# A change to a kernel

A Trainium2 kernel in raw Bass. Each change is traced through the code before it is run; then its result is given, and at the end why.

## The inputs

From the reference program:

~~~python
D_MODEL = 1024
BATCH = 1
SEQ = 512
DEPTH = 2
DEC_BATCH = 8
DEC_SEQ = 8
PAST_LEN = 4096
PAGE_SIZE = 128
HEAD_DIM = 64
HG_HEADS = 4
HG_DK = 64
HG_DV = 64
ATT_HEADS = 6
GLA_HEADS = 6
GLA_DK = 32
GLA_DV = 64
GLA_GATE_RANK = 16
GLA_TAU = 16.0
MIX_WIDTH = HG_HEADS * HG_DV + ATT_HEADS * HEAD_DIM + GLA_HEADS * GLA_DV
D_FF = 4 * D_MODEL
D_PLE = 256
ROPE_THETA = 500000.0
ROT_FRACTION = 4
DILATED_PATTERNS = ((128, 1), (512, 4), (2048, 16))
MAX_WINDOW = 2048
QUERY_BLOCK = 128
RECUR_CHUNK = 64
EPS = 1e-6
IN_SPLITS = (HG_HEADS * HG_DK, HG_HEADS * HG_DK, HG_HEADS * HG_DV, HG_HEADS * HG_DV,
             ATT_HEADS * HEAD_DIM, ATT_HEADS * HEAD_DIM, ATT_HEADS * HEAD_DIM,
             GLA_HEADS * GLA_DK, GLA_HEADS * GLA_DK, GLA_HEADS * GLA_DV, GLA_GATE_RANK, GLA_HEADS * GLA_DV)
D_IN = sum(IN_SPLITS)
kernel_name = 'hybrid_hgrn2_dilated_gla_decode_step'
_drawn_inputs = setup_inputs
def setup_inputs(seed: int = 0) -> dict:
    key = jax.random.key(seed)
    ks = jax.random.split(key, 24)
    f32 = jnp.float32
    win = min(MAX_WINDOW, PAST_LEN)
    def nrm(k, shape, scale):
        return jax.random.normal(k, shape, f32) * scale
    def gain(k, n):
        return 1.0 + 0.1 * jax.random.normal(k, (DEPTH, n), f32)
    return {
        'x_prompt': nrm(ks[0], (BATCH, SEQ, D_MODEL), 1.0),
        'x_sample': nrm(ks[1], (DEC_BATCH, DEC_SEQ, D_MODEL), 1.0),
        'state_hgrn': nrm(ks[2], (DEPTH, DEC_BATCH, HG_HEADS, HG_DK, HG_DV), 0.5),
        'state_gla': nrm(ks[3], (DEPTH, DEC_BATCH, GLA_HEADS, GLA_DK, GLA_DV), 0.5),
        'cache_k': nrm(ks[4], (DEPTH, DEC_BATCH, win, ATT_HEADS, HEAD_DIM), 1.0),
        'cache_v': nrm(ks[5], (DEPTH, DEC_BATCH, win, ATT_HEADS, HEAD_DIM), 1.0),
        'p_prompt': nrm(ks[6], (DEPTH, BATCH, SEQ, D_PLE), 1.0),
        'p_sample': nrm(ks[7], (DEPTH, DEC_BATCH, DEC_SEQ, D_PLE), 1.0),
        'norm_pre_mix': gain(ks[8], D_MODEL),
        'w_in': nrm(ks[9], (DEPTH, D_MODEL, D_IN), D_MODEL ** -0.5),
        'hgrn_lb': nrm(ks[10], (DEPTH, HG_HEADS * HG_DK), 0.5),
        'hgrn_norm': gain(ks[11], HG_HEADS * HG_DV),
        'attn_norm': gain(ks[12], ATT_HEADS * HEAD_DIM),
        'gla_w_gate2': nrm(ks[13], (DEPTH, GLA_GATE_RANK, GLA_HEADS * GLA_DK), GLA_GATE_RANK ** -0.5),
        'gla_b_gate': nrm(ks[14], (DEPTH, GLA_HEADS * GLA_DK), 0.1),
        'gla_norm': gain(ks[15], GLA_HEADS * GLA_DV),
        'w_out': nrm(ks[16], (DEPTH, MIX_WIDTH, D_MODEL), MIX_WIDTH ** -0.5),
        'norm_post_mix': gain(ks[17], D_MODEL),
        'norm_pre_mlp': gain(ks[18], D_MODEL),
        'w_up': nrm(ks[19], (DEPTH, D_MODEL, D_FF), D_MODEL ** -0.5),
        'w_down': nrm(ks[20], (DEPTH, D_FF, D_MODEL), D_FF ** -0.5),
        'norm_post_mlp': gain(ks[21], D_MODEL),
        'w_ple_gate': nrm(ks[22], (DEPTH, D_MODEL, D_MODEL), D_MODEL ** -0.5),
        'w_ple': nrm(ks[23], (DEPTH, D_PLE, D_MODEL), D_PLE ** -0.5),
    }
def setup_inputs(seed=0):
    import zlib
    import numpy as np
    out = dict(_drawn_inputs(seed))
    spreads = {}
    factors = {}
    for name, (base, spread) in spreads.items():
        noise = np.random.default_rng([zlib.crc32(name.encode()), seed]).standard_normal(out[name].shape)
        drawn = base * np.exp(spread * noise) if base else spread * noise
        out[name] = __import__('jax').numpy.asarray(drawn.astype(out[name].dtype))
    for name, factor in factors.items():
        out[name] = (out[name] * factor).astype(out[name].dtype)
    return out
~~~

## The kernel

This version passes the check below. Parts that the changes do not touch are left out, as marked.

~~~python
import math
from contextlib import ExitStack
import numpy as np
import concourse.bass as bass
from concourse import mybir
from concourse.alu_op_type import AluOpType as ALU
F32 = mybir.dt.float32
F32R = mybir.dt.float32r
U32 = mybir.dt.uint32
ACT = mybir.ActivationFunctionType
AX_X = mybir.AxisListType.X
P = 128
D_MODEL, DEPTH = 1024, 2
SEQ, DEC_BATCH, DEC_SEQ = 512, 8, 8
NEW = DEC_BATCH * DEC_SEQ
T = SEQ + NEW
HALF = T // 2
KT = D_MODEL // P
D_FF = 4 * D_MODEL
FT = D_FF // P
# ... lines 21 to 32 left out
ROWS = 96
# ... lines 34 to 38 left out
R_OUT = R_IN2 + len(IN2)
R_PLE = R_OUT + KT
R_UP = R_PLE + 2
R_GATE = R_UP + 2 * FT
UNITS = R_GATE + KT
CHUNKS = FT // KT
RAW = 4
SPLITS = 3
SPLIT = list(range(R_PLE)) + list(range(R_UP, UNITS))
HEADS = 10
HEAD_AT = [(0, 0, 64), (0, 64, 64), (1, 0, 64), (1, 64, 64)] + \
          [(2, 32 * j, 32) for j in range(4)] + [(3, 0, 32), (3, 32, 32)]
GROUPS = [(0, 2), (1, 3), (4, 8), (5, 9), (6,), (7,)]
SLOT = {h: i for i, h in enumerate([h for g in GROUPS for h in g])}
FIRST_SLOT = [sum(len(g) for g in GROUPS[:i]) for i in range(len(GROUPS))]
LEVELS = [0, 1, 2, 4, 8, 16, 32]
SMALL = [l for l, h in enumerate(LEVELS) if 2 * h <= DEC_SEQ]
# ... lines 56 to 67 stand in the diff
XORDER = [0, 1, 5, 6, 7, 2, 3, 4]
EARLY, AHEAD = 5, 2
def slot_of(r):
    return r % RAW
def former(r):
    return max((q for q in range(r) if slot_of(q) == slot_of(r)), default=None)
def loads(r):
    return sum(slot_of(q) == slot_of(r) for q in range(RAW, r + 1))
# ... lines 76 to 85 left out
C_EPS = C_SCALE + 1
C_END = C_EPS + 1
W_PRE, W_MIX, W_MLP, W_DOWN, W_O = 0, 8, 16, 24, 32
# ... lines 89 to 92 left out
W_END = W_G2 + 2 * P
# ... lines 94 to 145 left out
        self.eng, self.sem, self.n = eng, sem, 0
# ... lines 147 to 154 left out
def build(nc, x_t, consts, params, w_first, p_t, s0_in, w_units, ck, cv,
          y_out, kp_out, kn_out, vp_out, vn_out, ck_out, cv_out, sp_out, ss_out):
    with ExitStack() as ctx:
        def sb(name, cols):
            return ctx.enter_context(nc.sbuf_tensor(name, [P, cols], F32))
        sems = []
        def sem(name):
            sems.append(ctx.enter_context(nc.semaphore(name)))
            return sems[-1]
# ... lines 164 to 172 left out
        par = sb("par", W_END)
        ebl_sb = sb("ebl", 4 * 16)
        small = sb("small", 64)
        H = h_sb[:, :].rearrange("p (k t) -> p k t", k=KT)
        X = x_sb[:, :].rearrange("p (k t) -> p k t", k=KT)
# ... lines 178 to 182 left out
        EPS_C = con[:, C_EPS:C_EPS + 1]
        NMAX, SUM, REC = small[:, 0:4], small[:, 4:8], small[:, 8:12]
        NMAXS, SUMS, RECS = small[:, 12:15], small[:, 15:16], small[:, 16:18]
        LB, OMLB, LBT = small[:, 20:22], small[:, 22:24], small[:, 24:32]
        pair = [ctx.enter_context(nc.psum_tensor(f"pair{i}", [P, 2, 512], F32)) for i in range(4)]
        bank = [pair[i // 2][:, i % 2] for i in range(8)]
        def home(name):
            return pair[2 if name in APART else Q[name] % 2]
# ... lines 191 to 199 left out
        x_hi, x_split, u_sq, u_hi, u_split = (sem(n) for n in ("x_hi", "x_split", "u_sq", "u_hi", "u_split"))
# ... lines 201 to 204 left out
        lin_mm, lin_ev = sem("lin_mm"), sem("lin_ev")
        act_steps, dve_steps, pool_steps = sem("act_steps"), sem("dve_steps"), sem("pool_steps")
        sq_pre, acc_pre, xn_ready, rs_ready = sem("sq_pre"), sem("acc_pre"), sem("xn_ready"), sem("rs_ready")
        acc_ready = sem("acc_ready")
# ... lines 209 to 223 left out
        pt_mm, pt_ev = sem("pt_mm"), sem("pt_ev")
        k_landed, v_landed = [[sem(f"{n}_landed{i}") for i in range(2)] for n in "kv"]
        ss_mm, ss_max, ss_exp, ss_p = sem("ss_mm"), sem("ss_max"), sem("ss_exp"), sem("ss_p")
        sp_mm, sp_ev, so_mm, os_ev, st_mm, so_ev = (sem(n) for n in ("sp_mm", "sp_ev", "so_mm", "os_ev", "st_mm", "so_ev"))
        so_mm_h, so_read, rso_ready, pv_mm, pv_ev = (sem(n) for n in ("so_mm_h", "so_read", "rso_ready", "pv_mm", "pv_ev"))
        sqa, att_ready = sem("sqa"), sem("att_ready")
# ... lines 230 to 235 stand in the diff
        assert last - first + 1 == len(sems)
        def used_up(r):
            if r < R_V:
                return lin_mm, Q[IN1[r]] + 1
            if r < R_IN2:
                return v_used, r - R_V + 1
            if r < R_OUT:
                return lin_mm, Q[IN2[r - R_IN2]] + 1
            if r < R_PLE:
                return lin_mm, Q[f"out{r - R_OUT}"] + 1
            if r < R_UP:
                return side_mm, D[f"ple{4 * (r - R_PLE) + 3}"] + 1
            if r < R_GATE:
                c, j = divmod(r - R_UP, 2 * KT)
                return (lin_mm, Q[f"up{c * KT + j}"] + 1) if j < KT else (side_mm, D[f"down{c}{j - KT}"] + 1)
            return lin_mm, Q[f"gate{r - R_GATE}"] + 1
        def freed(r):
            return (w_split, SPLIT.index(r) + 1) if r in SPLIT else used_up(r)
# ... lines 254 to 270 left out
        with nc.Block() as block:
            @block.sync
            def _(sp):
                sp.dma_start(h_sb[:, :], x_t).then_inc(s_x, 16)
                sp.dma_start(con[:, :], consts).then_inc(s_con, 16)
                sp.dma_start(par[:, :], params[0]).then_inc(s_par0, 16)
# ... lines 277 to 280 left out
            def _(act):
                act.wait_ge(s_x, 16)
                for k in range(KT):
                    nc.scalar.activation(X[:, k], H[:, k], ACT.Square).then_inc(s_sq, 1)
            @block.vector
            def _(dve):
                for k in range(1, KT):
# ... lines 288 to 290 left out
                    nc.vector.tensor_tensor(X[:, 0], X[:, 0], X[:, k], ALU.add).then_inc(s_acc, 1)
        with nc.Fori(0, DEPTH) as layer:
# ... lines 293 to 317 left out
            I_OUT = SPLIT.index(R_OUT)
            I_UP = I_OUT + KT
# ... lines 320 to 324 left out
            with nc.Block() as block:
# ... lines 326 to 349 left out
                XH, XL = (v[:, :].rearrange("p (k t) -> p k t", k=KT) for v in (xnh_sb, xnl_sb))
                SUM_PRE = X[:, 0]
                RS = at(9728, T)
# ... lines 353 to 382 left out
                def _(sp):
# ... lines 384 to 401 left out
                    sp.wait_ge(lin_mm, Q[IN2[-1]] + 1)
# ... lines 403 to 431 left out
                def _(pool):
                    pool.wait_ge(lin_mm, 2)
# ... lines 434 to 436 left out
                    for h in range(HEADS):
                        if h == 0:
                            pool.wait_ge(qi_ready, 1)
                            pool.wait_ge(lin_ev, Q["vs1"] + 1)
# ... lines 441 to 443 left out
                        nc.gpsimd.tensor_tensor(
                            vx, V[0:NEW, TT, v_cols(h):v_cols(h) + 64].rearrange("p (a v) -> p a v", a=1).to_broadcast([NEW, DEC_BATCH, 64]),
                            con[0:NEW, C_BATCH:C_BATCH + DEC_BATCH].rearrange("p (b a) -> p b a", a=1).to_broadcast([NEW, DEC_BATCH, 64]),
                            ALU.mult).then_inc(vx_ready, 1)
# ... lines 448 to 451 left out
                    nc.gpsimd.tensor_tensor(GATES[:, 0:2], GATES[:, 0:2], PT_IN, ALU.mult).then_inc(gate_ready, 1)
                    pool.wait_ge(gate_sig, 2)
                    nc.gpsimd.tensor_tensor(GATES[:, 2:5], GATES[:, 2:5], LV[0][:, 0:3], ALU.mult).then_inc(gate_ready, 1)
# ... lines 455 to 466 left out
                def _(pe):
                    def claim(name):
                        q = Q[name]
                        if q >= 2:
                            pe.wait_ge(lin_ev, q - 1)
                        return pair[q % 2]
                    ps = claim("sum_pre")
# ... lines 474 to 476 left out
                    mm.then_inc(lin_mm, 1)
# ... lines 478 to 487 left out
                    pe.wait_ge(w_split, TOGETHER)
                    for s in range(KT + BEHIND[-1]):
                        if s < KT:
                            pe.wait_ge(x_split, s + 1)
                        for u, lag in enumerate(BEHIND):
                            if 0 <= s - lag < KT:
                                mm = steps(home(IN1[u]), w_hi_part(u), w_lo_part(u), s - lag)
                                if s - lag == KT - 1:
                                    mm.then_inc(lin_mm, 1)
                    for i, name in enumerate(IN1):
                        if i < TOGETHER:
                            continue
                        ps = claim(name)
# ... lines 501 to 504 left out
                        mm.then_inc(lin_mm, 1)
                        if name == "hq0":
                            pe.wait_ge(s_par0, 16)
                            pe.wait_ge(lin_ev, Q["gq1"] + 1)
                            for z in range(2):
                                ps = claim(f"z{z}")
# ... lines 511 to 513 left out
                                mm.then_inc(lin_mm, 1)
                    for g in range(2):
                        ps = claim(f"vs{g}")
                        for j in range(4):
                            i = R_V + 4 * g + j
                            pe.wait_ge(w_split, i + 1)
                            for tt in (TT, 0, 1, 2, 3):
# ... lines 521 to 530 left out
                                if tt == TT and j == 3:
                                    mm.then_inc(lin_mm, 1)
                            mm.then_inc(v_used, 1)
                    def project(n, lo=0, hi=6 * KT):
# ... lines 535 to 548 left out
                        if hi == 6 * KT:
                            mm.then_inc(lin_mm, 1)
                    def total(name, lhsT, tiles, ready):
                        ps = claim(name)
                        pe.wait_ge(*ready)
                        for half in range(2):
                            for i, t in enumerate(tiles):
                                mm = nc.tensor.matmul(ps[:, half, 0:HALF], lhsT, t[:, half * HALF:(half + 1) * HALF],
                                                      start=i == 0, stop=i == len(tiles) - 1)
                        mm.then_inc(lin_mm, 1)
# ... lines 559 to 644 left out
                    def partners(i):
                        pe.wait_ge(lin_ev, Q[IN2[5 + i]] + 1)
# ... lines 647 to 846 left out
                    pe.wait_ge(w_split, I_OUT + AHEAD)
                    pe.wait_ge(x_split, KT + EARLY)
# ... lines 849 to 857 left out
                def _(act):
                    st = Steps(act, act_steps)
                    A = nc.scalar.activation
                    def two(ap):
                        return ap.rearrange("p (a t) -> p a t", a=2)
                    def evac(name, dst, func=ACT.Copy, **kw):
                        act.wait_ge(lin_mm, Q[name] + 1)
                        A(two(dst), home(name)[:, :, 0:HALF], func, **kw).then_inc(lin_ev, 1)
                    def leading(dst, src, done):
                        return A(dst, src, ACT.Copy).then_inc(done, 1)
                    def split_w(i):
                        if i < RAW:
                            act.wait_ge(s_w0[i], 16)
                        else:
                            act.wait_ge(w_landed[slot_of(i)], 16 * loads(i))
                        if w_former(i) is not None:
                            act.wait_ge(*used_up(w_former(i)))
                        leading(w_hi_part(i), raw(i), w_hi)
# ... lines 876 to 878 left out
                    act.wait_ge(lin_mm, Q["sum_pre"] + 1)
                    A(two(RS), pair[Q["sum_pre"] % 2][:, :, 0:HALF], ACT.Ln, scale=1.0 / D_MODEL, bias=EPS_C).then_inc(lin_ev, 1)
                    act.wait_ge(lin_ev, Q["sum_pre"] + 1)
                    A(RS, RS, ACT.Exp, scale=-0.5).then_inc(rs_ready, 1)
# ... lines 883 to 886 left out
                    A(LBT[:, 2:6], LBT[:, 2:6], ACT.Exp).then_inc(lb_exp, 1)
# ... lines 888 to 890 left out
                    act.wait_ge(lin_ev, Q["hf1"] + 1)
# ... lines 892 to 902 left out
                    act.wait_ge(lin_ev, Q["z1"] + 1)
# ... lines 904 to 906 left out
                    A(LV[1][:, 2:4], LV[1][:, 2:4], ACT.Ln, bias=1.0).then_inc(z_log, 1)
                    act.wait_ge(f_ready, 1)
                    A(LV[0][:, 0:2], LV[0][:, 0:2], ACT.Ln).then_inc(g_ready, 1)
# ... lines 910 to 916 left out
                    A(LV[1], B, ACT.Exp).then_inc(eb_exp, 1)
                    split_w(11)
                    act.wait_ge(kd_diff, 2)
                    A(LV[0], LV[0], ACT.Exp).then_inc(kd_exp, 1)
                    split_w(12)
                    split_w(13)
                    for g in range(2):
                        act.wait_ge(v_used, 4 * (g + 1))
                        A(V[0:NEW, TT, 512 * g:512 * g + 512], pair[Q[f"vs{g}"] % 2][P - NEW:P, 0, :], ACT.Copy).then_inc(lin_ev, 1)
                        for tt in range(TT):
                            A(V[:, tt, 512 * g:512 * g + 512], bank[4 + tt], ACT.Copy).then_inc(v_ev, 1)
# ... lines 928 to 932 left out
                    def rstd(name, dst, scale):
                        act.wait_ge(lin_mm, Q[name] + 1)
                        A(two(dst), pair[Q[name] % 2][:, :, 0:HALF], ACT.Ln, scale=scale, bias=EPS_C).then_inc(lin_ev, 1)
                        act.wait_ge(lin_ev, Q[name] + 1)
                        A(dst, dst, ACT.Exp, scale=-0.5).then_inc(rs_ready, 1)
                    def kd_turned(tt):
                        m = P if tt < TT else NEW
                        act.wait_ge(kdt_mm, tt + 1)
                        A(KDT[0:m, tt], bank[4 + tt % 2][0:m, :], ACT.Copy).then_inc(kdt_ev, 1)
                    def carried(i):
                        act.wait_ge(in_mm, i + 1)
                        A(OI[:, i, CH:SEQ], bank[4 + i % 2][:, CH:SEQ], ACT.Copy)
                        A(OI[:, i, SEQ:T], bank[4 + i % 2][:, 0:NEW], ACT.Copy).then_inc(in_ev, 1)
                    def decays(l):
                        act.wait_ge(lv_diff, l)
                        v = LV[l % 2] if l in SMALL else LV[l % 2][:, :, 0:SEQ]
                        A(v, v, ACT.Exp).then_inc(lv_exp, 1)
# ... lines 950 to 971 left out
                    act.wait_ge(lin_ev, Q[IN2[4]] + 1)
# ... lines 973 to 975 left out
                    def partner(i):
# ... lines 977 to 981 left out
                        A(two(ROTMP[i % 2]), pair[3][:, :, 0:HALF], ACT.Copy).then_inc(rot_ev, 1)
# ... lines 983 to 993 left out
                    act.wait_ge(lin_mm, Q[IN2[-1]] + 1)
                    for i in range(5):
                        act.wait_ge(o_ready, i + 1)
                        A(SQO[i], X[:, xo[i]], ACT.Square).then_inc(sqo, 1)
                    def ln_o(i):
                        act.wait_ge(so_mm_h, i + 1)
                        A(two(SQO[i]), pair[3][:, :, 0:HALF], ACT.Ln, scale=1.0 / 64, bias=EPS_C).then_inc(so_read, 1)
# ... lines 1001 to 1005 left out
                    def p_turned(i):
                        act.wait_ge(pt_mm, i + 1)
                        A(PTP[i % 2][:, 0:width(i)], bank[6][:, 0:width(i)], ACT.Copy).then_inc(pt_ev, 1)
                    def p_out(c):
                        act.wait_ge(pv_mm, c + 1)
                        act.wait_ge(gate_ready, 6)
                        A(SQA[:, c, 0:SEQ], bank[7][:, :], ACT.Square).then_inc(sqa, 1)
                        A(X[:, 2 + c, 0:SEQ], bank[7][:, :], ACT.Copy).then_inc(pv_ev, 1)
# ... lines 1014 to 1017 left out
                    def s_turned(p):
                        act.wait_ge(sp_mm, p + 1)
                        A(PTB[:, 0:KC].rearrange("p (a k) m -> p a (k m)", a=2), pair[1][:, :, 0:5 * ROWS], ACT.Copy)
                        A(PTB[0:NEW, KC], bank[0][0:NEW, 0:ROWS], ACT.Copy).then_inc(sp_ev, 1)
                    def s_outputs(p):
                        act.wait_ge(so_mm, 2 * p + 2)
                        act.wait_ge(ss_p, p + 1)
                        A(OS[p % 2][0:ROWS, :], bank[3][0:ROWS, 0:256], ACT.Copy,
                          scale=RECS[0:ROWS, p % 2:p % 2 + 1]).then_inc(os_ev, 1)
# ... lines 1027 to 1033 left out
                    for u in range(len(COUPLES)):
# ... lines 1035 to 1046 left out
                        for i in range(2 * u, min(2 * u + 2, 5)):
                            A(SQO[i], SQO[i], ACT.Exp, scale=-0.5).then_inc(rso_ready, 1)
# ... lines 1049 to 1065 left out
                    A(SQA[:, :, SEQ:T], X[:, 2:5, SEQ:T], ACT.Square).then_inc(sqa, 1)
# ... lines 1067 to 1071 left out
                def _(dve):
                    st = Steps(dve, dve_steps)
                    tt_, ts_, stt = nc.vector.tensor_tensor, nc.vector.tensor_scalar, nc.vector.scalar_tensor_tensor
                    def remainder(dst, src, hi, done):
                        return tt_(dst, src, hi.bitcast(F32), ALU.subtract).then_inc(done, 1)
                    def split_w(i):
                        dve.wait_ge(w_hi, i + 1)
                        remainder(w_lo_part(i), raw(i), w_hi_part(i), w_split)
# ... lines 1080 to 1082 left out
                    tt_(LBT[:, 4:6], par[:, W_LB + 2:W_LB + 4], LBT[:, 0:2], ALU.subtract).then_inc(lb_exp, 1)
# ... lines 1084 to 1086 left out
                    dve.wait_ge(rs_ready, 1)
                    for k in range(KT + 1):
                        if k < KT:
                            stt(XN[:, k], H[:, k], par[:, W_PRE + k:W_PRE + k + 1], RS, ALU.mult, ALU.mult).then_inc(xn_ready, 1)
                        if k >= 1:
                            dve.wait_ge(x_hi, k)
# ... lines 1093 to 1104 left out
                    for i in range(2):
                        n = st.mark(ts_(f[:, i], f[:, i], OMLB[:, i:i + 1], LB[:, i:i + 1], ALU.mult, ALU.add))
                    st.after(n)
                    ts_(K4[:, 0:2], f, -1.0, 1.0, ALU.mult, ALU.add).then_inc(f_ready, 1)
# ... lines 1109 to 1111 left out
                    st.step(stt(LV[0][:, 2:4], LV[1][:, 0:2], 0.0, LV[1][:, 2:4], ALU.min, ALU.subtract))
                    st.step(ts_(LV[0][:, 2:4], LV[0][:, 2:4], 1.0 / 16, None, ALU.mult))
                    split_w(8)
                    dve.wait_ge(g_ready, 1)
                    for r in range(4):
                        nc.vector.tensor_tensor_scan(B[:, r], RESET, LV[0][:, r], 0.0, ALU.mult, ALU.add).then_inc(b_ready, 1)
                    split_w(9)
                    dve.wait_ge(b_ready, 4)
                    for s in range(2):
                        shape = [P, 4, NC, CH] if s == 0 else [P, 4, DEC_BATCH, DEC_SEQ]
                        tt_(chunks_of(LV[0], s), last_of(B, s).to_broadcast(shape), chunks_of(B, s),
                            ALU.subtract).then_inc(kd_diff, 1)
# ... lines 1124 to 1127 left out
                    n = st.mark(nc.vector.tensor_copy(EBL[:, :, 8:16], LV[1][:, :, SEQ + DEC_SEQ - 1:T:DEC_SEQ]))
                    dve.wait_ge(kd_exp, 1)
                    dve.wait_ge(lin_ev, Q["gk1"] + 1)
                    tt_(LV[0], LV[0], K4, ALU.mult).then_inc(kd_ready, 1)
                    tt_(QI, Q4, LV[1], ALU.mult).then_inc(qi_ready, 1)
                    for i in range(12, 19):
# ... lines 1134 to 1140 stand in the diff
                            st.step(tt_(SC[:, c], SC[:, c - 1],
                                        EBL[:, :, c:c + 1].to_broadcast([P, 4, 64]), ALU.mult))
                        dve.wait_ge(u_mm, c + 1)
                        ins = tt_(SC[:, c], SC[:, c], add, ALU.add) if c > 0 else nc.vector.tensor_copy(SC[:, c], add)
                        ins.then_inc(u_ev, 1)
                        dve.wait_ge(u_ev, c + 1)
# ... lines 1147 to 1150 left out
                    for r in range(4):
# ... lines 1152 to 1154 left out
                        st.step(tt_(s, s, EBL[0:n, r, 8:16].rearrange("p (b a) -> p b a", a=1).to_broadcast([n, DEC_BATCH, 64]), ALU.mult))
                        dve.wait_ge(us_mm, [2, 4, 8, 10][r])
                        tt_(s, s, bank[6 + r % 2][0:n, :].rearrange("p (b v) -> p b v", v=64), ALU.add).then_inc(us_ev, 1)
                    def diff(l):
# ... lines 1159 to 1163 left out
                        st.mark(tt_(d0, mid, b0, ALU.subtract))
                        tt_(d1, b1, mid, ALU.subtract).then_inc(lv_diff, 1)
                    def scale(l):
# ... lines 1167 to 1169 left out
                        n = st.mark(tt_(d0, d0, blocks(K4, h, 0)[0], ALU.mult))
                        st.after(n)
                        tt_(d1, d1, blocks(Q4, h, 1)[0], ALU.mult).then_inc(lv_ready, 1)
                    def rotate(i):
# ... lines 1174 to 1177 left out
                        tt_(ROTQK[:, i], ROTQK[:, i], ROTMP[i % 2], ALU.add).then_inc(rot_ready, 1)
# ... lines 1179 to 1216 left out
                    for t in range(5):
# ... lines 1218 to 1223 left out
                        tt_(x[:, SEQ:T], OI[:, t, SEQ:T], bank[4 + 2 * (t % 2)][:, 4 * CH:5 * CH], ALU.add).then_inc(o_ready, 1)
                    def o_norm(i):
# ... lines 1226 to 1228 left out
                        tt_(x, x, GATES[:, i], ALU.mult).then_inc(gate_ready, 1)
# ... lines 1230 to 1239 left out
                    def p_norm(i):
# ... lines 1241 to 1243 left out
                        ts_(sm, sm, REC[:, i % 4:i % 4 + 1], None, ALU.mult).then_inc(ps_p, 1)
# ... lines 1245 to 1275 left out
                    for u in range(len(COUPLES)):
# ... lines 1277 to 1291 left out
                        if 8 <= u < 11:
                            for n in range(2 * (u - 8), min(2 * (u - 7), EARLY)):
                                k = XORDER[n]
                                dve.wait_ge(x_hi, KT + n + 1)
                                remainder(OL[:, XLPLACE[k]], X[:, k], OH[:, XPLACE[k]], x_split)
                        if 9 <= u < 9 + AHEAD:
                            dve.wait_ge(w_hi, I_OUT + u - 8)
                            remainder(w_ahead(wal_sb, u - 9), raw(R_OUT + u - 9), w_ahead(wah_sb, u - 9), w_split)
                    s_out(PAIRS - 1)
                    rstd("sum_att")
                    for i in range(3):
                        stt(X[:, 2 + i], X[:, 2 + i], par[:, W_O + 2 + i:W_O + 3 + i], RSA, ALU.mult, ALU.mult).then_inc(att_ready, 1)
                    for n in range(EARLY, KT):
                        k = XORDER[n]
                        dve.wait_ge(x_hi, KT + n + 1)
                        remainder(OL[:, XLPLACE[k]], X[:, k], OH[:, XPLACE[k]], x_split)
# ... lines 1308 to 1310 left out
            y_sb = later("y", 4608, KT * T, F32)
            uh_sb, ul_sb = later("u_hi_part", 9216, KT * T), later("u_lo_part", 13824, KT * T)
            wh_sb, wl_sb = later("w_hi_part", 18432, SPLITS * 1024), later("w_lo_part", 21504, SPLITS * 1024)
            tmp_sb = later("tmp", 24576, 6 * T, F32)
            with nc.Block() as block:
                XH, XL, UH, UL, Y = (tiles(v) for v in (xh_sb, xl_sb, uh_sb, ul_sb, y_sb))
# ... lines 1317 to 1323 stand in the diff
                def w_part(sb_, i):
                    return sb_[:, (i % SPLITS) * 1024:(i % SPLITS + 1) * 1024]
                @block.sync
                def _(sp):
                    for r in range(R_OUT + RAW, UNITS):
                        if r == R_OUT + RAW + 3:
                            sp.wait_ge(lin_mm, Q[f"out{AHEAD - 1}"] + 1)
# ... lines 1331 to 1334 left out
                    sp.dma_start(par[:, :], params[bass.ds(layer + 1, 1)].rearrange("l p n -> (l p) n")).then_inc(s_par, 16)
# ... lines 1336 to 1343 left out
                def _(pool):
                    for b in range(2, DEC_BATCH):
                        pool.wait_ge(lin_mm, Q[f"up{5 * (b - 2)}"] + 1)
                        copy_cache(pool, b)
                @block.tensor
                def _(pe):
                    def split_product(ps, i, xh, xl, done, ready=None, order=range(KT)):
                        pe.wait_ge(w_split, i + 1)
                        wh, wl = w_part(wh_sb, i), w_part(wl_sb, i)
                        for n, k in enumerate(order):
                            if ready is not None:
                                pe.wait_ge(ready[0], ready[1] + n + 1)
                            cols = slice(k * P, (k + 1) * P)
                            for half in range(2):
                                out, t = ps[:, half, 0:HALF], slice(half * HALF, (half + 1) * HALF)
# ... lines 1359 to 1362 left out
                    def claim(name):
                        q = Q[name]
                        pe.wait_ge(lin_ev, q - 1)
                        return pair[q % 2]
                    def claim_side(name):
                        q = D[name]
# ... lines 1369 to 1377 stand in the diff
                                k = s - lag
                                if not 0 <= k < KT:
                                    continue
                                wh, wl, cols = w_part(wh_sb, i), w_part(wl_sb, i), slice(k * P, (k + 1) * P)
                                for half in range(2):
                                    out, t = home(name)[:, half, 0:HALF], slice(half * HALF, (half + 1) * HALF)
                                    nc.tensor.matmul(out, wh[:, cols], XH[:, k, t], start=k == 0, stop=False)
                                    nc.tensor.matmul(out, wh[:, cols], XL[:, k, t], start=False, stop=False)
                                    mm = nc.tensor.matmul(out, wl[:, cols], XH[:, k, t], start=False, stop=k == KT - 1)
# ... lines 1387 to 1398 stand in the diff
                            pe.wait_ge(x_split, KT + n + 1)
                            k = XORDER[n]
                            cols = slice(k * P, (k + 1) * P)
                            for half in range(2):
                                out, t = home(f"out{u}")[:, half, 0:HALF], slice(half * HALF, (half + 1) * HALF)
                                nc.tensor.matmul(out, wh[:, cols], OH[:, XPLACE[k], t], start=False, stop=False)
                                nc.tensor.matmul(out, wh[:, cols], OL[:, XLPLACE[k], t], start=False, stop=False)
                                mm = nc.tensor.matmul(out, wl[:, cols], OH[:, XPLACE[k], t], start=False, stop=n == KT - 1)
                        mm.then_inc(lin_mm, 1)
                    for j in range(AHEAD, KT):
                        ps = claim(f"out{j}")
                        pe.wait_ge(w_split, I_OUT + j + 1)
                        wh, wl = w_part(wh_sb, I_OUT + j), w_part(wl_sb, I_OUT + j)
                        for n, k in enumerate(XORDER):
                            cols = slice(k * P, (k + 1) * P)
                            for half in range(2):
                                out, t = ps[:, half, 0:HALF], slice(half * HALF, (half + 1) * HALF)
# ... lines 1416 to 1418 left out
                        mm.then_inc(lin_mm, 1)
                    def ple(n):
# ... lines 1421 to 1423 left out
                        ps = claim_side(f"ple{n}")
                        for half in range(2):
                            for k in range(2):
                                o = (2 * (n % 4) + k) * P
                                mm = nc.tensor.matmul(ps[:, half, 0:HALF], raw(r)[:, o:o + P],
                                                      PT_IN[:, k, half * HALF:(half + 1) * HALF], start=k == 0, stop=k == 1)
                        mm.then_inc(side_mm, 1)
                    pe.wait_ge(s_pt, 16)
                    ple(0)
                    ple(1)
# ... lines 1434 to 1448 stand in the diff
                    total("sum_down", 3)
                    claim("gate0")
                    claim("gate1")
                    pe.wait_ge(side_ev, len(SIDE))
                    together([(f"gate{k}", I_GATE + k) for k in range(TOGETHER)], 3 * KT)
                    for k in range(TOGETHER, KT):
                        split_product(claim(f"gate{k}"), I_GATE + k, XH, XL, lin_mm)
                @block.scalar
                def _(act):
                    A = nc.scalar.activation
                    def two(ap):
                        return ap.rearrange("p (a t) -> p a t", a=2)
                    def leading(dst, src, done):
                        return A(dst, src, ACT.Copy).then_inc(done, 1)
                    def split_w(i):
                        if i < len(SPLIT):
                            r = SPLIT[i]
                            act.wait_ge(w_landed[slot_of(r)], 16 * loads(r))
                            if i >= I_OUT + AHEAD + SPLITS:
                                act.wait_ge(*used_up(SPLIT[i - SPLITS]))
                            leading(w_part(wh_sb, i), raw(r), w_hi)
                    def rstd(name):
                        act.wait_ge(lin_mm, Q[name] + 1)
# ... lines 1472 to 1477 stand in the diff
                        A(two(ACC if k == 0 else TMP[k % 2]), src, ACT.Square).then_inc(done, 1)
                    nc.scalar.preload_act_table_set("natural_log_exp_and_others")
                    split_w(I_OUT + AHEAD)
                    for k in range(KT):
                        name = f"out{k}"
                        act.wait_ge(lin_mm, Q[name] + 1)
                        ps = home(name)[:, :, 0:HALF]
                        square(k, ps, sq_mix, acc_mix)
                        A(two(Y[:, k]), ps, ACT.Copy).then_inc(lin_ev, 1)
                        if k < KT - 1:
                            split_w(I_OUT + k + SPLITS)
                    def ple(n):
                        act.wait_ge(side_mm, n + 1)
                        A(two(PL[n]), pair[2 + n % 2][:, :, 0:HALF], ACT.Copy).then_inc(side_ev, 1)
                    act.wait_ge(x_split, 2 * KT)
                    ple(0)
                    ple(1)
                    rstd("sum_mix")
                    for k in range(KT):
# ... lines 1497 to 1515 stand in the diff
                        for n in range(KT):
                            i, q = I_UP + 2 * KT * c + KT + n, D[f"down{c}{n}"]
                            if c == 0:
                                act.wait_ge(side_mm, q + 1)
                                A(two(Y[:, n]), pair[2 + q % 2][:, :, 0:HALF], ACT.Copy).then_inc(side_ev, 1)
                            split_w(i + SPLITS)
                            if c == CHUNKS - 1:
                                act.wait_ge(side_ev, q + 1)
                                if n == 0:
                                    act.wait_ge(u_split, FT)
                                square(n, two(Y[:, n]), sq_down, acc_down)
                    rstd("sum_down")
                    for k in range(KT):
                        act.wait_ge(h_down, k + 1)
                        leading(XH[:, k], H[:, k], x_hi)
                    def square_new(k):
# ... lines 1532 to 1534 left out
                        A(X[:, 0] if k == 0 else SQN[k % 2], H[:, k], ACT.Square).then_inc(sq_pre, 1)
                    for k in range(KT):
# ... lines 1537 to 1539 left out
                        act.wait_ge(lin_mm, Q[name] + 1)
                        A(two(TMP[k % 2]), home(name)[:, :, 0:HALF], ACT.Sigmoid).then_inc(lin_ev, 1)
                        split_w(I_GATE + k + SPLITS)
# ... lines 1543 to 1546 left out
                def _(dve):
                    st = Steps(dve, dve_steps_b)
                    tt_, stt = nc.vector.tensor_tensor, nc.vector.scalar_tensor_tensor
                    def remainder(dst, src, hi, done):
                        return tt_(dst, src, hi.bitcast(F32), ALU.subtract).then_inc(done, 1)
                    def split_w(i):
                        if i < len(SPLIT):
# ... lines 1554 to 1560 stand in the diff
                            dve.wait_ge(done, k - 1)
                        ins = tt_(ACC, ACC, TMP[k % 2], ALU.add)
                        ins.then_inc(acc_ready if k == KT - 1 else done, 1)
                    def two(ap):
                        return ap.rearrange("p (a t) -> p a t", a=2)
                    split_w(I_OUT + AHEAD)
                    for k in range(KT):
                        if k >= 1:
                            accumulate(k, sq_mix, acc_mix)
                        if k < KT - 1:
                            split_w(I_OUT + k + SPLITS)
                    rstd("sum_mix")
                    def normed(k, w):
                        return stt(Y[:, k], Y[:, k], par[:, w + k:w + k + 1], RS, ALU.mult, ALU.mult).then_inc(y_normed, 1)
                    def add_residual(k, n, ready):
# ... lines 1576 to 1606 stand in the diff
                        for n in range(KT):
                            i, q = I_UP + 2 * KT * c + KT + n, D[f"down{c}{n}"]
                            if c > 0:
                                dve.wait_ge(side_ev, D[f"down{c - 1}{n}"] + 1)
                                dve.wait_ge(side_mm, q + 1)
                                tt_(two(Y[:, n]), two(Y[:, n]), pair[2 + q % 2][:, :, 0:HALF], ALU.add).then_inc(side_ev, 1)
                            split_w(i + SPLITS)
                            if c == CHUNKS - 1 and n >= 2:
                                accumulate(n - 1, sq_down, acc_down)
                    accumulate(KT - 1, sq_down, acc_down)
                    rstd("sum_down")
                    for k in range(KT + 2):
# ... lines 1619 to 1622 left out
                        if k >= 2:
                            dve.wait_ge(x_hi, 3 * KT + k - 1)
                            remainder(XL[:, k - 2], H[:, k - 2], XH[:, k - 2], x_split)
                    def add_square(k):
# ... lines 1627 to 1629 left out
                        tt_(X[:, 0], X[:, 0], SQN[k % 2], ALU.add).then_inc(acc_pre, 1)
                    for k in range(KT):
                        split_w(I_GATE + k + SPLITS)
                        dve.wait_ge(lin_ev, Q[f"gate{k}"] + 1)
                        if k == 0:
                            dve.wait_ge(x_split, 4 * KT)
                        st.step(tt_(TMP[k % 2], TMP[k % 2], PL[k], ALU.mult))
                        tt_(H[:, k], H[:, k], TMP[k % 2], ALU.add).then_inc(z_used, 1)
# ... lines 1638 to 1650 left out
def kernel(**inputs):
# ... lines 1652 to 1660 left out
    def units(w):
# ... lines 1662 to 1664 left out
    par = np.zeros((DEPTH + 1, P, W_END), f)
    s0 = np.zeros((DEPTH, P, DEC_BATCH, 4, 64), f)
    cols = dict(zip(IN_NAMES, np.split(np.arange(sum(IN_SPLITS)), np.cumsum(IN_SPLITS)[:-1])))
    for l in range(DEPTH):
# ... lines 1669 to 1693 left out
        up, down = units(a["w_up"][l]), units(a["w_down"][l]).reshape(KT, CHUNKS, P, 1024)
# ... lines 1695 to 1767 left out
~~~

## The check

Each version is built for the chip and then run in the instruction-level simulator with its race detector on. The run must end, and the outputs must be finite and agree with the reference within bounds. A version can fail by a data race, a semaphore race, a deadlock, NaN or inf, wrong values, a read of memory that it has not written, or a refusal by the build. The simulator fills memory that was never written with NaN and refuses most reads of bytes that still belong to an earlier tile.

## Change 1, to the kernel above

~~~diff
--- before.py
+++ after.py
@@ -56,12 +56,13 @@
 LIN = (["sum_pre", "hf0", "hf1", "gq1", "hq0", "z0", "z1", "hq1", "gq0", "gk0", "gk1"]
        + ["vs0", "vs1"]
        + IN2 + ["sum_att"]
-       + [f"out{n}" for n in range(KT)] + ["sum_mix", "sum_mlp"] + [f"up{n}" for n in range(FT)]
+       + [f"out{n}" for n in range(KT)] + ["sum_mix"] + [f"up{n}" for n in range(FT)]
        + ["sum_down"] + [f"gate{n}" for n in range(KT)])
 Q = {name: i for i, name in enumerate(LIN)}
 assert len(Q) == len(LIN)
 SIDE = [f"ple{n}" for n in range(KT)] + [f"down{c}{n}" for c in range(CHUNKS) for n in range(KT)]
 D = {name: i for i, name in enumerate(SIDE)}
+NORMS = ["sum_pre", "sum_att", "sum_mix", "sum_mlp", "sum_down"]
 TOGETHER = 3
 BEHIND = (0, 1, 3)
 APART = ("gq1", "out1", "up2", "gate2")
@@ -230,6 +231,7 @@
         h_saved, h_back = sem("h_saved"), sem("h_back")
         rot_mm, rot_ev = sem("rot_mm"), sem("rot_ev")
         sq_mix, sq_h, h_mix = sem("sq_mix"), sem("sq_h"), sem("h_mix")
+        mlp_mm, mlp_read = sem("mlp_mm"), sem("mlp_read")
         acc_mix, acc_h, xm_ready = sem("acc_mix"), sem("acc_h"), sem("xm_ready")
         sq_down, acc_down, h_down, z_used = sem("sq_down"), sem("acc_down"), sem("h_down"), sem("z_used")
         first, last = min(s.num for s in sems), max(s.num for s in sems)
@@ -1134,7 +1136,7 @@
                         split_w(i)
                     st = Steps(dve, dve_steps_m)
                     def rstd(name):
-                        dve.wait_ge(rs_ready, [n for n in LIN if n.startswith("sum")].index(name) + 1)
+                        dve.wait_ge(rs_ready, NORMS.index(name) + 1)
                     for c in range(NC):
                         add = bank[4 + c % 4][:, 0:256].rearrange("p (r v) -> p r v", r=4)
                         if c > 0:
@@ -1317,7 +1319,6 @@
                 tmp = tmp_sb[:, :].rearrange("p (k t) -> p k t", k=6)
                 TMP, ACC, RS = [tmp[:, 0], tmp[:, 1]], tmp[:, 2], tmp[:, 3]
                 SQN = [ACC, RS]
-                XT = [X[:, 0], X[:, 1]]
                 PL = [X[:, 2 + k] for k in range(6)] + [tmp[:, 4], tmp[:, 5]]
                 def raw(r):
                     return raw_sb[:, slot_of(r) * 1024:(slot_of(r) + 1) * 1024]
@@ -1369,9 +1370,11 @@
                         if q >= 2:
                             pe.wait_ge(side_ev, q - 1)
                         return pair[2 + q % 2]
-                    def together(units, ready):
+                    def together(units, ready, then=None):
                         pe.wait_ge(w_split, units[-1][1] + 1)
                         for s in range(KT + BEHIND[-1]):
+                            if s == KT and then is not None:
+                                then()
                             if s < KT:
                                 pe.wait_ge(x_split, ready + s + 1)
                             for (name, i), lag in zip(units, BEHIND):
@@ -1387,12 +1390,12 @@
                                 if k == KT - 1:
                                     mm.then_inc(lin_mm, 1)
                     def total(name, ready):
-                        ps = claim(name)
+                        ps = pair[3] if name == "sum_mlp" else claim(name)
                         pe.wait_ge(acc_ready, ready)
                         for half in range(2):
                             mm = nc.tensor.matmul(ps[:, half, 0:HALF], ONES, ACC[:, half * HALF:(half + 1) * HALF],
                                                   start=True, stop=True)
-                        mm.then_inc(lin_mm, 1)
+                        mm.then_inc(mlp_mm if name == "sum_mlp" else lin_mm, 1)
                     for u in range(AHEAD):
                         wh, wl = w_ahead(wah_sb, u), w_ahead(wal_sb, u)
                         for n in range(EARLY, KT):
@@ -1434,15 +1437,16 @@
                     total("sum_mix", 1)
                     for n in range(2, KT):
                         ple(n)
-                    total("sum_mlp", 2)
                     claim("up0")
                     claim("up1")
                     pe.wait_ge(side_ev, KT)
-                    together([(f"up{j}", I_UP + j) for j in range(TOGETHER)], 2 * KT)
+                    together([(f"up{j}", I_UP + j) for j in range(TOGETHER)], 2 * KT, lambda: total("sum_mlp", 2))
                     for c in range(CHUNKS):
                         i = I_UP + 2 * KT * c
                         for j in range(TOGETHER if c == 0 else 0, KT):
                             split_product(claim(f"up{c * KT + j}"), i + j, XH, XL, lin_mm)
+                        if c == 0:
+                            pe.wait_ge(mlp_read, 1)
                         for n in range(KT):
                             split_product(claim_side(f"down{c}{n}"), i + KT + n, UH, UL, side_mm,
                                           (u_split, c * KT) if n == 0 else None)
@@ -1472,6 +1476,11 @@
                         A(two(RS), pair[Q[name] % 2][:, :, 0:HALF], ACT.Ln, scale=1.0 / D_MODEL, bias=EPS_C).then_inc(lin_ev, 1)
                         act.wait_ge(lin_ev, Q[name] + 1)
                         A(RS, RS, ACT.Exp, scale=-0.5).then_inc(rs_ready, 1)
+                    def rstd_mlp():
+                        act.wait_ge(mlp_mm, 1)
+                        A(two(RS), pair[3][:, :, 0:HALF], ACT.Ln, scale=1.0 / D_MODEL, bias=EPS_C).then_inc(mlp_read, 1)
+                        act.wait_ge(mlp_read, 1)
+                        A(RS, RS, ACT.Exp, scale=-0.5).then_inc(rs_ready, 1)
                     def square(k, src, done, used):
                         if k >= 3:
                             act.wait_ge(used, k - 2)
@@ -1497,19 +1506,16 @@
                         if k + 2 < KT:
                             ple(k + 2)
                         act.wait_ge(h_mix, k + 1)
-                        square(k, two(H[:, k]), sq_h, acc_h)
-                    split_w(I_OUT + KT - 1 + SPLITS)
-                    rstd("sum_mlp")
-                    for k in range(KT):
-                        act.wait_ge(xm_ready, k + 1)
-                        leading(XH[:, k], XT[k % 2], x_hi)
+                        A(XH[:, k], H[:, k], ACT.Copy, scale=par[:, W_MLP + k:W_MLP + k + 1]).then_inc(x_hi, 1)
+                        A(Y[:, k], H[:, k], ACT.Square).then_inc(sq_h, 1)
+                        if k == 4:
+                            split_w(I_OUT + KT - 1 + SPLITS)
+                    rstd_mlp()
                     for c in range(CHUNKS):
                         for j in range(KT):
                             g, i = c * KT + j, I_UP + 2 * KT * c + j
-                            if g >= 2:
-                                act.wait_ge(u_split, g - 1)
-                            act.wait_ge(lin_mm, Q[f"up{g}"] + 1)
-                            A(two(TMP[g % 2]), home(f"up{g}")[:, :, 0:HALF], ACT.Relu).then_inc(lin_ev, 1)
+                            act.wait_ge(lin_ev, Q[f"up{g}"] + 1)
+                            A(TMP[g % 2], TMP[g % 2], ACT.Square).then_inc(u_sq, 1)
                             split_w(i + SPLITS)
                             act.wait_ge(u_sq, g + 1)
                             leading(UH[:, j], TMP[g % 2], u_hi)
@@ -1554,7 +1560,7 @@
                             dve.wait_ge(w_hi, i + 1)
                             remainder(w_part(wl_sb, i), raw(SPLIT[i]), w_part(wh_sb, i), w_split)
                     def rstd(name):
-                        dve.wait_ge(rs_ready, [n for n in LIN if n.startswith("sum")].index(name) + 1)
+                        dve.wait_ge(rs_ready, NORMS.index(name) + 1)
                     def accumulate(k, squared, done):
                         dve.wait_ge(squared, k + 1)
                         if k >= 2:
@@ -1576,31 +1582,31 @@
                         dve.wait_ge(y_normed, n + 1)
                         tt_(H[:, k], H[:, k], Y[:, k], ALU.add).then_inc(ready, 1)
                     dve.wait_ge(h_back, 16)
-                    for k in range(KT + 2):
+                    for k in range(KT + 3):
                         if k < KT:
                             normed(k, W_MIX)
                         if 1 <= k <= KT:
                             add_residual(k - 1, k - 1, h_mix)
+                        if 2 <= k <= KT + 1:
+                            j = k - 2
+                            dve.wait_ge(x_hi, 2 * KT + j + 1)
+                            stt(XL[:, j], H[:, j], par[:, W_MLP + j:W_MLP + j + 1], XH[:, j].bitcast(F32),
+                                ALU.mult, ALU.subtract).then_inc(x_split, 1)
                         if k >= 4:
-                            accumulate(k - 3, sq_h, acc_h)
-                    accumulate(KT - 1, sq_h, acc_h)
-                    split_w(I_OUT + KT - 1 + SPLITS)
+                            j = k - 3
+                            dve.wait_ge(sq_h, j + 1)
+                            if j >= 2:
+                                dve.wait_ge(acc_h, j - 1)
+                            tt_(ACC, Y[:, 0] if j == 1 else ACC, Y[:, j], ALU.add).then_inc(acc_ready if j == KT - 1 else acc_h, 1)
+                        if k == 6:
+                            split_w(I_OUT + KT - 1 + SPLITS)
                     rstd("sum_mlp")
-                    dve.wait_ge(h_mix, KT)
-                    for k in range(KT + 1):
-                        if k < KT:
-                            if k >= 2:
-                                dve.wait_ge(x_split, 2 * KT + k - 1)
-                            stt(XT[k % 2], H[:, k], par[:, W_MLP + k:W_MLP + k + 1], RS, ALU.mult, ALU.mult).then_inc(xm_ready, 1)
-                        if k >= 1:
-                            dve.wait_ge(x_hi, 2 * KT + k)
-                            remainder(XL[:, k - 1], XT[(k - 1) % 2], XH[:, k - 1], x_split)
                     for c in range(CHUNKS):
                         for j in range(KT):
                             g, i = c * KT + j, I_UP + 2 * KT * c + j
                             t = TMP[g % 2]
-                            dve.wait_ge(lin_ev, Q[f"up{g}"] + 1)
-                            tt_(t, t, t, ALU.mult).then_inc(u_sq, 1)
+                            dve.wait_ge(lin_mm, Q[f"up{g}"] + 1)
+                            stt(two(t), home(f"up{g}")[:, :, 0:HALF], 0.0, two(RS), ALU.max, ALU.mult).then_inc(lin_ev, 1)
                             split_w(i + SPLITS)
                             dve.wait_ge(u_hi, g + 1)
                             remainder(UL[:, j], t, UH[:, j], u_split)
~~~

### Trace

1. The hunks, in diff order.
 - `LIN` loses `sum_mlp`, so every `Q` from `up0` on drops by one. `NORMS` is added.
 - Semaphores `mlp_mm` and `mlp_read` are added.
 - Both DVE `rstd` functions index `NORMS`.
 - `XT` (X[:,0], X[:,1]) is removed.
 - `together` gains a `then` callback at s == 8.
 - `total("sum_mlp")` targets pair[3] and increments `mlp_mm`. PE waits `mlp_read` before the first down products.
 - ACT gains `rstd_mlp`. Its mix loop writes XH from H with scale par, and squares H into Y. ACT's Relu becomes an in-place Square of TMP.
 - DVE writes XL directly, accumulates from Y into ACC, and evacuates each `up` bank with max and mult by RS.

2. Arithmetic. The old path normalised H·w by RS per token, multiplied by W, then took relu and square. The new path forms z = W(H·w), then max(z, 0)·RS, then squares. RS is positive and depends only on the column (token), so relu(z·RS) = relu(z)·RS. XH is the leading part of H·w, and XL is `H*par - XH`. The same product is split, so the values agree to rounding.

3. Numbering. Let a = Q["sum_att"]. Then out0..out7 are a+1..a+8, sum_mix is a+9, up0..up31 are a+10..a+41, sum_down is a+42 and gate0 is a+43. `claim("up0")` waits lin_ev ≥ a+9, so out7, the previous holder of that parity, has been read. `claim("up1")` waits a+10, so sum_mix has been read. `up2` lives in pair[2] under `pe.wait_ge(side_ev, KT)`. `claim("up3")` waits a+12, which covers up1, on the same parity. `claim("sum_down")` waits a+41, which covers up30. `gate0` waits a+42, which covers up31. Both readers use `home` or `Q % 2`, so the parity shift is consistent.

4. Does pair[3] collide? ple7 (D = 7) is its last holder, and its copy increments side_ev to 8, which PE awaits before `together`. At s = 8 the sum starts in pair[3], while up0 has finished and up1 and up2 accumulate in other banks. No start flag therefore clears a live group. down01 (D = 9) is the next user, and its claim needs only side_ev ≥ 8, already true. The added `pe.wait_ge(mlp_read, 1)` closes that. down00 is in pair[2], which up2 held. up4's claim waits lin_ev a+13, which covers up2's read, and precedes down00.

5. lin_mm and lin_ev counts. The sum no longer counts on either. `together` increments lin_mm for up0 at s = 7, up1 at s = 8 and up2 at s = 10, in order. lin_ev now has two writers. ACT's sum_mix increment precedes its Exp (rs_ready 3). DVE's first up increment follows `rstd("sum_mlp")` (rs_ready 4), so the two are ordered. ACT's sum_down increment needs lin_mm for sum_down. That needs acc_ready from DVE, issued after up31's evacuation. No wait can be met by a mixture.

6. rs_ready. `NORMS.index` gives pre 1, att 2, mix 3, mlp 4, down 5. ACT raises it once per norm in that order, `rstd_mlp` included. This closes.

7. Mix loop on ACT and DVE, by hand. At k = 0 DVE norms Y0. At k = 1 it norms Y1 and adds residual 0 (h_mix 1). ACT then writes XH[0] (x_hi 2·8+1) and Y0 = H0² (sq_h 1). At k = 2 DVE waits x_hi 17 and writes XL[0]. At k = 4, j = 1: it waits sq_h 2 and writes ACC = Y0+Y1, acc_h 1. At j = 2 it waits acc_h 1. At k = 10, j = 7: it waits sq_h 8 and acc_h 6, then acc_ready reaches 2. XL's last index is j = 7 at k = 9. All indices stay in 0..7.

8. Is Y overwritten too soon? ACT squares into Y[k] only after h_mix k+1, and that increment sits on the add that read Y[k]. Its next writer is down00's evacuation, which depends on u_split, hence on rs_ready 4 and on the ACC additions. ACC's earlier reader, the sum_mix matmul, precedes rs_ready 3. RS is rewritten by `rstd_mlp` after acc_ready 2. DVE had by then waited on y_normed for every n, so all readers of the old RS are complete.

9. The moved split of unit I_UP+2. ACT at k == 4 waits w_landed of R_UP+2, whose former slot holder is R_PLE, freed at side_mm 4. ACT has copied ple(6) by then, so side_mm ≥ 7. The split part it replaces is out7's, long used. DVE at k == 6 first needs x_hi 21 and sq_h 4, which ACT issues by k = 4, then the w_hi from the split right after. There is no cycle. PE's x_split waits run up to 24, and DVE reaches 24 without needing `mlp_mm`. The callback then needs acc_ready 2, which needs no up product.

10. Up loop. At g = 0 DVE waits lin_mm, writes TMP[0] and increments lin_ev. ACT squares (u_sq 1), splits, then copies to UH (u_hi 1). DVE waits u_hi 1 and writes UL. The waits on w_hi cross safely, because ACT's split comes after its Square and requires only its unit's load (slot last held by R_PLE+1, freed at side_mm 8) and lin_mm of up0.

11. Does the write of TMP[0] at g = 2 race with g = 0's readers? ACT's UH copy at g = 0 is covered by DVE's own u_hi 1 wait. The reader `remainder(UL[:, j], t, ...)` is DVE's own, and the former u_split wait has gone from ACT. Between them stand the stt for g = 1, ACT's Square waiting on its lin_ev, the UH copy, and DVE's wait u_hi 2. The stt for g = 1 was queued after that remainder, and the Trainium skill (PSUM page) describes VectorE's queue as strict FIFO. Its observed completion thus stands after the remainder. This closes through `dve.wait_ge(u_hi, g + 1)`, on that FIFO property.

12. At g = 8 UL[0] is rewritten while down0n read it before. lin_mm for up8 comes after all down0 matmuls on PE, and the Trainium skill's TensorE page has matmuls completing in program order. UH follows through lin_ev.

13. Operand legality. The new stt has one PSUM input and one SBUF tensor, both [P, 2, 288], an immediate 0.0, and fp32 output to SBUF. That meets the one-PSUM-input rule the Trainium skill gives for VectorE. Copy with a [P,1] scale already appears in `s_outputs`. `two` is defined in the DVE function before use. The semaphore pair lies inside the contiguous range the assertion tests.

14. XH and XL are now written while ple(3..7) may still read PT_IN and raw. The placements of xh, xl and PT_IN are in left-out lines, so an overlap cannot be settled. The out products' reads of OH and OL are complete through lin_mm of sum_mix. W_MLP in par is loaded well before. Left-out waits on `xm_ready`, if any, cannot be seen.

15. Weighing. No printed line yields a fault. The riskiest new access is the sum in pair[3], closed by `pe.wait_ge(side_ev, KT)` before and `pe.wait_ge(mlp_read, 1)` after. Next is the DVE rewrite of TMP, closed by the u_hi chain. The remaining doubt is the unseen placement of XH against PT_IN. The forecast is a pass.

Verdict before the run: it passes the check (chance of passing: 82 in 100).

### Result

The version passed the check. It also gave the right result on a Trainium2 chip.

## Why change 1 passed

A near version deadlocked:

~~~text
DeadlockException: Deadlock detected!
simulate(): machine quiescent with 38 timeline(s) still parked — deadlock:
  Core 0: ACT waits for SP, SP waits for PE, PE waits for ACT.
  The program has branches, so an instruction said to be still to come may never run.
  Core 0: ACT is stuck at I-9374 (EventSemaphore, just before kernel.py:1466): w_landed3 (Sem118) is 128 and must be >= 144. SP I-167 (DMACopy, kernel.py:383) adds 16 on each pa
~~~

From that version to this one:

~~~diff
--- before.py
+++ after.py
@@ -1494,5 +1494,6 @@
                         square(k, ps, sq_mix, acc_mix)
                         A(two(Y[:, k]), ps, ACT.Copy).then_inc(lin_ev, 1)
-                        split_w(I_OUT + k + SPLITS)
+                        if k < KT - 1:
+                            split_w(I_OUT + k + SPLITS)
                     def ple(n):
                         act.wait_ge(side_mm, n + 1)
@@ -1508,4 +1509,6 @@
                         A(XH[:, k], H[:, k], ACT.Copy, scale=par[:, W_MLP + k:W_MLP + k + 1]).then_inc(x_hi, 1)
                         A(Y[:, k], H[:, k], ACT.Square).then_inc(sq_h, 1)
+                        if k == 4:
+                            split_w(I_OUT + KT - 1 + SPLITS)
                     rstd_mlp()
                     for c in range(CHUNKS):
@@ -1571,5 +1574,6 @@
                         if k >= 1:
                             accumulate(k, sq_mix, acc_mix)
-                        split_w(I_OUT + k + SPLITS)
+                        if k < KT - 1:
+                            split_w(I_OUT + k + SPLITS)
                     rstd("sum_mix")
                     def normed(k, w):
@@ -1595,4 +1599,6 @@
                                 dve.wait_ge(acc_h, j - 1)
                             tt_(ACC, Y[:, 0] if j == 1 else ACC, Y[:, j], ALU.add).then_inc(acc_ready if j == KT - 1 else acc_h, 1)
+                        if k == 6:
+                            split_w(I_OUT + KT - 1 + SPLITS)
                     rstd("sum_mlp")
                     for c in range(CHUNKS):
~~~

The easiest place to break was the split of weight unit `R_UP+2`, index `I_OUT + KT - 1 + SPLITS` = `I_OUT+10`. Its raw slot was last held by `R_PLE`, which `used_up` frees only at side_mm 4, after ple(3). PE cannot issue ple(2) until side_ev ≥ 1, and ACT's copy of ple(0) comes after the out loop.

The near version let the out loop run `split_w(I_OUT + k + SPLITS)` at k = 7 as well. ACT then waited for the load, SP's load waited for ple(3), and PE waited for ACT's ple(0) copy. The message names exactly that ring (ACT, SP, PE) and the stuck wait, w_landed3 at 128 of 144, the ninth load of its slot. The message does not name the unit, but the split of `R_UP+2` is the only one that the repair moves.

Here `if k < KT - 1` keeps that split out of the loop, and `if k == 4` places it after ACT's copy of ple(6), so side_mm is at least 7. DVE's half at `if k == 6` comes after waits for x_hi 21 and sq_h 4 and itself waits for that split's w_hi; ACT issues all three by the end of its k = 4 trip, which needs only h_mix 5 from DVE's k = 5.

The deciding rule comes from the code: a wait placed in an in-order stream must not depend on a later instruction of that stream. The message confirms the ring. The moved sum is separately guarded by `pe.wait_ge(side_ev, KT)` and `pe.wait_ge(mlp_read, 1)`.

The trace in hindsight. The forecast was right. Step 9 decided the place where the near version died: it found former holder R_PLE, side_mm 4, and ple(6) copied, so at least 7. It did not say that one trip of the earlier loop would deadlock.

Recounted and correct: a+9 to a+43 in step 3, the pair[3] handover in step 4, rs_ready 1 to 5, x_split 24, acc_h 6 and [P, 2, 288]. 

Step 11 leaned on VectorE's FIFO queue for the dropped u_split wait; the race detector and the chip run both accepted it. Step 14 rested on left-out placements of XH, XL and PT_IN; the passing runs settle that no overlap spoils the tested result.

To carry over. When a weight split or other slot-dependent wait moves along an in-order engine's stream, find which use frees the slot and check that nothing this use needs comes later in the same stream.
